# A change to a kernel

A Trainium2 kernel in Tile. Each change is traced through the code before it is run; then its result is given, and at the end why.

## The inputs

From the reference program:

~~~python
D_MODEL = 1024
BATCH = 1
SEQ = 256
DEPTH = 2
RWKV_HEADS = 8
RWKV_HEAD_DIM = 64
RWKV_WIDTH = RWKV_HEADS * RWKV_HEAD_DIM
DECAY_LORA = 64
ICLR_LORA = 64
GATE_LORA = 128
RWKV_GN_EPS = 64e-5
RWKV_COLS = 3 * RWKV_WIDTH + DECAY_LORA + ICLR_LORA + GATE_LORA
RWKV_SPLITS = (RWKV_WIDTH, 2 * RWKV_WIDTH, 3 * RWKV_WIDTH, 3 * RWKV_WIDTH + DECAY_LORA, 3 * RWKV_WIDTH + DECAY_LORA + ICLR_LORA)
NSA_Q_HEADS = 8
NSA_KV_HEADS = 2
NSA_GROUP = NSA_Q_HEADS // NSA_KV_HEADS
NSA_HEAD_DIM = 64
NSA_WIDTH = NSA_Q_HEADS * NSA_HEAD_DIM
CMP_STRIDE = 16
CMP_BLOCK = 2 * CMP_STRIDE
CMP_HIDDEN = 256
SEL_BLOCK = 64
SEL_TOPK = 16
WINDOW = 512
Q_BLOCK = 128
FORCE_SCORE = 1e4
NEG_INF = -1e30
ROPE_THETA = 500000.0
ROPE_DIM = NSA_HEAD_DIM // 4
KV_COLS = 6 * NSA_KV_HEADS * NSA_HEAD_DIM
NSA_GATE_COLS = 3 * NSA_Q_HEADS
MERGE_COLS = 2 * D_MODEL
IN_COLS = RWKV_COLS + NSA_WIDTH + KV_COLS + NSA_GATE_COLS + MERGE_COLS
N_EXPERTS = 16
N_GROUPS = 4
TOP_K = 2
D_EXPERT = 512
~~~

The reference program's inputs, by name, type and shape:

~~~text
x: float32 [1, 256, 1024]
c: float32 [1, 1024]
w_ada: float32 [2, 1024, 6144]
b_ada: float32 [2, 6144]
norm_g: float32 [2, 2, 1024]
w_in: float32 [2, 1024, 5144]
b_in: float32 [2, 5144]
rwkv_mu: float32 [2, 1792]
rwkv_w0: float32 [2, 512]
rwkv_w2: float32 [2, 64, 512]
rwkv_a0: float32 [2, 512]
rwkv_a2: float32 [2, 64, 512]
rwkv_g2: float32 [2, 128, 512]
rwkv_k_k: float32 [2, 512]
rwkv_k_a: float32 [2, 512]
rwkv_r_k: float32 [2, 8, 64]
rwkv_gn_g: float32 [2, 512]
rwkv_gn_b: float32 [2, 512]
qk_norm_g: float32 [2, 4, 64]
cmp_pos: float32 [2, 2, 32, 64]
cmp_w1: float32 [2, 2, 2048, 256]
cmp_w2: float32 [2, 2, 256, 64]
w_up_rwkv: float32 [2, 512, 1024]
w_up_nsa: float32 [2, 512, 1024]
w_out: float32 [2, 1024, 1024]
router_w: float32 [1024, 16]
router_b: float32 [16]
exp_w_gate: float32 [2, 16, 1024, 512]
exp_w_up: float32 [2, 16, 1024, 512]
exp_w_down: float32 [2, 16, 512, 1024]
~~~

## The kernel

This version passes the check below. Parts that the changes do not touch are left out, as marked.

~~~python
import itertools
import math
from contextlib import ExitStack, contextmanager
import numpy as np
import concourse.bass as bass
import concourse.tile as tile
from concourse import mybir
from concourse._compat import with_exitstack
F32 = mybir.dt.float32
F32R = mybir.dt.float32r
I32 = mybir.dt.int32
AF = mybir.ActivationFunctionType
ALU = mybir.AluOpType
AX = mybir.AxisListType
T = 256
D = 1024
L = 2
NK = D // 128
NE = 16
NPAIR = NE // 2
ORDER = (0, 1, 6, 7, 2, 3, 4, 5)
CAP = 64
LATER = 0
PW = (2,)
STEPS = "a p0 p1 a i0 a i1 k c0 a b p2 a i2 c1 h a p3 a i3 c2 a c3 a q z m4 r"
MS, MP, MQ = 0, 0, 0
XB = 4
RA_N, RB_N, RC_N = 3, 5, 6
NEG = -1e30
TINY = float(np.finfo(np.float32).tiny)
DEC = 0.5 * math.exp(-0.5)
GELU_C = math.sqrt(2.0 / math.pi)
MAGIC = float(0x5F3759DF)
V_ADA, V_NG, V_BIN, V_MU, V_W0, V_A0, V_KK, V_KA, V_RK, V_GNG, V_GNB, V_BM, V_C = (
    0, 48, 64, 78, 92, 96, 100, 104, 108, 112, 116, 120, 136)
NV = 144
C_ID, C_B64, C_TRI, C_SM, C_AM, C_CM, C_B8, C_LM = 0, 128, 256, 384, 640, 896, 1024, 1152
C_BM, C_DJ, C_IO, C_RM, C_LOW, C_COS, C_SIN, C_CC, C_CS, C_RI = (
    1536, 1552, 1560, 1816, 2072, 2088, 2104, 2120, 2128, 2136)
C_ST = 2138
NCST = 2170
R_B, R_G = 0, 1304
NR = 1304 + 256
M_WA, M_G2, M_C2, M_CP, M_WG = 0, 512, 1024, 1280, 1312
NM = 1312 + 192
def _rope(pos):
    inv = np.power(np.float32(500000.0), -np.arange(8, dtype=np.float32) * np.float32(2.0) / np.float32(16))
    ang = pos.astype(np.float32)[:, None] * inv[None, :].astype(np.float32)
    return np.cos(ang).astype(np.float32), np.sin(ang).astype(np.float32)
def _constants():
# ... lines 51 to 81 left out
    c[:32, C_CC:C_CC + 8] = np.tile(co, (2, 1))
    c[:32, C_CS:C_CS + 8] = np.tile(si, (2, 1))
# ... lines 84 to 88 left out
def tile_trunk(ctx: ExitStack, tc: tile.TileContext, a: dict, layers=L, dump=None):
    nc = tc.nc
    ve, ac, po, pe, sp = nc.vector, nc.scalar, nc.gpsimd, nc.tensor, nc.sync
    dump = dump or (lambda *x: None)
    cst = ctx.enter_context(tc.tile_pool(name="cst", bufs=1))
    ringa = ctx.enter_context(tc.tile_pool(name="ringa", bufs=RA_N, reuse_waits="tile"))
    ringd = ctx.enter_context(tc.tile_pool(name="ringd", bufs=1, reuse_waits="tile"))
    lay = ctx.enter_context(tc.tile_pool(name="lay", bufs=1))
    tn = ctx.enter_context(tc.tile_pool(name="tn", bufs=2))
    phase = {}
    def psum_phase(name, **bufs):
        if phase:
            phase["stack"].close()
        phase["stack"] = ExitStack()
        phase["pool"] = phase["stack"].enter_context(
            tc.tile_pool(name="ps" + name, bufs=2, space=bass.MemoryType.PSUM, reuse_waits="tile"))
        phase["bufs"] = bufs
    def ps(tag):
        return phase["pool"].tile([128, 512], F32, name="ps_" + tag, tag=tag, bufs=phase["bufs"][tag])
    C = cst.tile([128, NCST], F32, name="C")
    ac.dma_start(C[:, 0:128], a["cst"][:, 0:128])
    ident = C[:, C_ID:C_ID + 128]
    ones = cst.tile([128, 128], F32, name="ones")
    ve.memset(ones, 1.0)
    mhalf = cst.tile([128, 1], F32, name="mhalf")
    ve.memset(mhalf, -0.5)
    xT = cst.tile([128, NK, T], F32, name="xT")
    crow = cst.tile([128, D], F32, name="crow")
    rw = cst.tile([128, NK * NE + NE], F32, name="rw")
    @contextmanager
    def later(n):
        tc.cur_priority += n
        yield
        tc.cur_priority -= n
    def load(name, *idx, pool=None):
        w = (pool or ringa).tile([128, 2048], F32, name="w", tag="w")
        src = a[name]
        for i in idx:
            src = src[i]
        sp.dma_start(w, src)
        return w
    def rsqrt_n(x, n, pool, parts=128):
        it = pool.tile([128, n], I32, name="rs_i", tag=f"rs_i{n}")[:parts]
        h = pool.tile([128, n], F32, name="rs_h", tag=f"rs_h{n}")[:parts]
        t = pool.tile([128, n], F32, name="rs_t", tag=f"rs_t{n}")[:parts]
# ... lines 134 to 137 left out
        for i in range(3):
            ve.tensor_mul(t, y, y)
            ve.tensor_mul(t, t, h)
            y2 = pool.tile([128, n], F32, name="rs_y", tag=f"rs_y{n}_{i % 2}")[:parts]
            ve.scalar_tensor_tensor(y2, t, 1.5, y, op0=ALU.add, op1=ALU.mult)
            y = y2
        return y
    def rsqrt(x, n, pool, parts=128):
        if n not in PW:
            return rsqrt_n(x, n, pool, parts)
        y = pool.tile([128, n], F32, name="rs", tag=f"rs{n}")[:parts]
        po.tensor_tensor(y, x, mhalf[:parts].to_broadcast([parts, n]), op=ALU.pow)
        return y
    def bc(ap, shape):
        return ap.to_broadcast(shape)
    def load_vec(l):
        v = lay.tile([128, NV], F32, name="vec", tag="vec", bufs=2)
        ac.dma_start(v, a["vec"][l])
        return v
    def ada_begin(v):
        cs = lay.tile([128, NK], F32, name="cs", tag="cs")
        ac.activation(cs, v[:, V_C:V_C + 8], AF.Tanh, scale=0.5)
        ve.tensor_scalar(cs, cs, 0.5, 0.5, op0=ALU.mult, op1=ALU.add)
        ve.tensor_mul(cs, cs, v[:, V_C:V_C + 8])
        return cs
    def ada_piece(l, ci, mod, v):
        for r in range(2):
            w = load("ada", l, ci, r, pool=ringd).rearrange("p (j k) -> p j k", j=2)
            for j in range(2):
                o = 4 * ci + 2 * r + j
                ve.tensor_tensor_reduce(w[:, j, :], w[:, j, :], crow, 1.0, 0.0, op0=ALU.mult, op1=ALU.add,
                                        accum_out=mod[:, o:o + 1])
        ve.tensor_add(mod[:, ci * 4:ci * 4 + 4], mod[:, ci * 4:ci * 4 + 4], v[:, V_ADA + ci * 4:V_ADA + ci * 4 + 4])
    def sumsq(p, d, sq):
        ac.activation(sq, xT[:, d, :], AF.Square)
        for tt in range(2):
            pe.matmul(p[:, tt * 128:tt * 128 + 128], lhsT=sq[:, tt * 128:tt * 128 + 128], rhs=ones,
                      start=(d == 0 and tt == 0), stop=(d == NK - 1), skip_group_check=True)
    def norm_rs(p):
        ms = tn.tile([128, 2], F32, name="ms", tag="ms")
        ve.tensor_scalar(ms, p[:, 0:256:128], 1.0 / D, 1e-6, op0=ALU.mult, op1=ALU.add)
        return rsqrt(ms, 2, tn)
    def norm_gain(v, which, mod, sc0):
        G = tn.tile([128, NK], F32, name="ng", tag="ng")
        ve.scalar_tensor_tensor(G, mod[:, sc0:sc0 + 8], 1.0, v[:, V_NG + 8 * which:V_NG + 8 * which + 8],
                                op0=ALU.add, op1=ALU.mult)
        return G
    def rs_rows(rs):
        rx = tn.tile([128, 2, 128], F32, name="rx", tag="rx", bufs=1)
        ve.tensor_copy(rx, bc(rs.unsqueeze(2), [128, 2, 128]))
        pr = ps("tr")
        for tt in range(2):
            pe.transpose(pr[:, tt * 128:tt * 128 + 128], rx[:, tt, :], ident)
        r = lay.tile([128, T], F32, name="rsb", tag="rsb")
        ac.activation(r, pr[:, 0:T], AF.Copy)
        return r
    def norm_apply(hT, pr, G, mod, sh0):
        for k in range(NK):
            h = hT[:, k, 0:T]
            ve.scalar_tensor_tensor(h, xT[:, k, :], G[:, k:k + 1], pr[:, 0:T], op0=ALU.mult, op1=ALU.mult)
            ac.activation(h, h, AF.Identity, bias=mod[:, sh0 + k:sh0 + k + 1])
    def split(hi, lo, x):
        ac.activation(hi, x, AF.Copy)
        ve.tensor_sub(lo, x, hi.bitcast(F32))
    def split_w(pool, w):
        wh, wl = [pool.tile([128, NK, 128], F32R, name=f"w2{i}", tag=f"w2{i}") for i in range(2)]
        split(wh, wl, w)
        return wh, wl
    def mm3(out, w2, x2, ks=range(NK)):
        for k in ks:
            for i, j in ((0, 0), (1, 0), (0, 1)):
                pe.matmul(out, lhsT=w2[i][:, k, :], rhs=x2[j][:, k, :], start=(k == ks[0] and not (i or j)),
                          stop=(k == ks[-1] and j == 1), skip_group_check=True)
    persist = {}
    psum_phase("A0", mm=2, tr=2, rw=2, sq=1, rc=1)
    v = load_vec(0)
    sp.dma_start(xT, a["x"])
    cs = ada_begin(v)
    pss = ps("sq")
    for k in range(NK):
        sq = tn.tile([128, T], F32, name="nt1", tag="nt1")
        sumsq(pss, k, sq)
    persist["pr"] = rs_rows(norm_rs(pss))
    mod = lay.tile([128, 48], F32, name="mod", tag="mod", bufs=2)
    with tc.tile_pool(name="start", bufs=8, reuse_waits="tile") as start:
        csx = start.tile([128, NK, 32], F32, name="csx", tag="csx", bufs=1)
        ve.tensor_copy(csx, bc(cs.unsqueeze(2), [128, NK, 32]))
        part = start.tile([128, 1], F32, name="part", tag="part", bufs=1)
        ve.memset(part, 1.0 / 32)
        for ci in range(4):
            p = ps("mm")
            for r in range(2):
                w = load("ada0", ci, r, pool=start)
                for j in range(4):
                    pe.matmul(p[32 * j:32 * j + 32, :], lhsT=csx[:, 4 * r + j], rhs=w[:, 512 * j:512 * j + 512],
                              start=(r == 0), stop=(r == 1), skip_group_check=True)
            rows_ = start.tile([128, 512], F32, name="adar", tag="adar", bufs=2)
# ... lines 235 to 241 left out
    with tc.tile_pool(name="silu", bufs=1) as silu:
        t = silu.tile([128, D], F32, name="t")
# ... lines 244 to 247 left out
    for l in range(layers):
        mod, v = persist["mod"], persist["vec"]
        todo = [(l, ci, mod, v) for ci in range(4, 12)]
        if l + 1 < layers:
            mod2, v2 = lay.tile([128, 48], F32, name="mod", tag="mod", bufs=2), load_vec(l + 1)
            persist["mod"], persist["vec"] = mod2, v2
            todo += [(l + 1, ci, mod2, v2) for ci in range(4)]
        hT = lay.tile([128, NK, T + 1], F32, name="hT", tag="hT")
        norm_apply(hT, persist["pr"], norm_gain(v, 0, mod, 8), mod, 0)
        dump(f"h{l}", hT[:, :, 0:T])
        P = ExitStack()
        wk = P.enter_context(tc.tile_pool(name=f"wk{l}", bufs=1, reuse_waits="tile"))
        row = wk.tile([128, NR], F32, name="row")
        mis = wk.tile([128, NM], F32, name="mis")
# ... lines 262 to 266 left out
        hv = wk.tile([128, 8], F32, name="hv")
        ve.tensor_scalar(hv, v[:, V_W0:V_W0 + 8], 0.5, None, op0=ALU.mult)
        hka = wk.tile([128, 8], F32, name="hka")
        ve.tensor_scalar(hka[:, 0:4], v[:, V_KA:V_KA + 4], 0.5, None, op0=ALU.mult)
        ve.tensor_scalar(hka[:, 4:8], v[:, V_KA:V_KA + 4], -0.5, 1.0, op0=ALU.mult, op1=ALU.add)
        omu = wk.tile([128, 28], F32, name="omu")
        ve.tensor_scalar(omu[:, 0:14], v[:, V_MU:V_MU + 14], -1.0, 1.0, op0=ALU.mult, op1=ALU.add)
        ve.tensor_mul(omu[:, 14:28], omu[:, 0:14], v[:, V_BIN:V_BIN + 14])
        hbm = wk.tile([128, 16], F32, name="hbm")
        ve.tensor_scalar(hbm, v[:, V_BM:V_BM + 16], 0.5, None, op0=ALU.mult)
        yaT = wk.tile([128, 4, T], F32, name="yaT")
        ybT = wk.tile([128, 4, T], F32, name="ybT")
        win = persist.pop("win", {})
        def wcol(ci, l=l, win=win):
            if ci not in win:
                win[ci] = load("win", l, ci).rearrange("p (k n) -> p k n", k=NK)
            return win[ci]
        NA = ExitStack()
        nka = NA.enter_context(tc.tile_pool(name=f"nka{l}", bufs=1, reuse_waits="tile", side="right"))
        RP = ExitStack()
        rk3 = RP.enter_context(tc.tile_pool(name=f"ri{l}", bufs=1, reuse_waits="tile", side="right"))
        rk2 = RP.enter_context(tc.tile_pool(name=f"rk{l}", bufs=1, reuse_waits="tile", side="right"))
        RQ = ExitStack()
        rk1 = RQ.enter_context(tc.tile_pool(name=f"rp{l}", bufs=1, reuse_waits="tile"))
        def rt(shape, name, bufs=1, dt=F32):
            return (rk3 if name in ("Xs", "TT", "Tm", "Al") else rk2).tile([128] + shape, dt, name=name, tag=name, bufs=bufs)
        def rp(shape, name, bufs=1, dt=F32):
            return rk1.tile([128] + shape, dt, name=name, tag=name, bufs=bufs)
        def proj(col, j, out):
            ci, o = col
            w = wcol(ci)
            p = ps("mm")
            for k in range(NK):
                pe.matmul(p[:, 0:T], lhsT=w[:, k, o:o + 128], rhs=hT[:, k, 0:T], start=(k == 0), stop=(k == NK - 1))
            pb = rp([T + 1], "pb", 2)
            po.memset(pb[:, 0:1], 0.0)
            ac.activation(pb[:, 1:T + 1], p[:, 0:T], AF.Identity, bias=v[:, V_BIN + j:V_BIN + j + 1])
            t = rp([T], "pbt")
            ac.activation(t, p[:, 0:T], AF.Identity, scale=omu[:, j:j + 1], bias=omu[:, 14 + j:15 + j])
            ve.scalar_tensor_tensor(out, pb[:, 0:T], v[:, V_MU + j:V_MU + j + 1], t, op0=ALU.mult, op1=ALU.add)
# ... lines 307 to 309 left out
        TL = rp([2, T], "TL")
# ... lines 311 to 329 left out
        def prep(p):
# ... lines 331 to 348 left out
            GP = rt([4, 65], "GP", 2)
# ... lines 350 to 361 left out
            ve.tensor_scalar(s4, pss[:, 0:256:64], 1e-24, None, op0=ALU.max)
            rn = rsqrt(s4, 4, tn)
            rx = rp([T], "sq").rearrange("p (a d) -> p a d", a=4)
            ve.tensor_copy(rx, bc(rn.unsqueeze(2), [128, 4, 64]))
# ... lines 366 to 375 left out
            BK = rp([4, 128], "BK", 1)
# ... lines 377 to 379 left out
            AR, AT, RB = ARs[p % 2], ATs[p % 2], RBs[p % 2]
# ... lines 381 to 393 left out
            SC = rt([4, 256], "SC", 2)
# ... lines 395 to 407 left out
            UV = rt([4, 128], "UV", 2)
# ... lines 409 to 417 left out
        def inverse(p, AR, AT, RB, SC, UV, bkt, GP, gT, bon):
# ... lines 419 to 428 left out
            AB = rt([8, 4, 8], "AB", 1)
            ac.activation(AB.rearrange("p s c t -> p (s c t)"), pab[:, 0:256], AF.Copy)
            X = rt([4, 8], "X", 2)
# ... lines 432 to 436 left out
            TT = rt([4, 128], "TT", 2)
# ... lines 438 to 444 left out
            for li in range(3):
# ... lines 446 to 456 left out
                if li < 2:
                    Tm, TTn = rt([4, 128], "Tm", 2), rt([4, 128], "TT", 2)
                    ve.tensor_sub(TTn, TT, p24)
                    TT = TTn
# ... lines 461 to 463 left out
                    ac.activation(Tm.rearrange("p c n -> p (c n)"), p1, AF.Copy)
                else:
                    for h in range(2):
                        s = slice(64 * h, 64 * h + 64)
                        ve.tensor_sub(TTd[s], TT[s, :, s], p24[s, :, s])
            return TTd
        def chain(p, TTd, AR, AT, RB, SC, UV, bkt, GP, gT, bon):
            S = None
            pRY, pUS = ps("sq"), ps("rc")
            pR, pY = pRY[:, 0:256], pRY[:, 256:512]
            for c in range(4):
# ... lines 475 to 486 left out
                if c < 3:
# ... lines 488 to 492 left out
                    if c:
                        ve.tensor_add(Sn, S, pS[:, 0:64])
                        ve.tensor_scalar(Sn, Sn, GP[:, c, 64:65], None, op0=ALU.mult)
                    else:
                        ve.tensor_scalar(Sn, pS[:, 0:64], GP[:, c, 64:65], None, op0=ALU.mult)
                for h in range(2):
# ... lines 499 to 504 left out
                if c < 3:
                    S = Sn
# ... lines 507 to 516 left out
            ve.tensor_scalar(var, var, 1.0 / 64, 64e-5, op0=ALU.mult, op1=ALU.add)
            rstd = rsqrt(var, 4, tn)
            po.tensor_mul(yc, yc, rstd.unsqueeze(2).to_broadcast([128, 4, 64]))
            pyt = pUS[:, 256:512]
# ... lines 521 to 530 left out
        def ada_step():
            if todo:
                ada_piece(*todo.pop(0))
        merged = iter(range(16))
        def merges(n, h2=None):
            for j in itertools.islice(merged, n):
                w = wcol(12 + j // 2)
                p = ps("sq" if h2 and j % 3 == 2 else "mm")
                o = 128 * (j % 2)
                if h2:
                    mm3(p[:, 0:T], split_w(wsp, w[:, :, o:o + 128]), h2)
                else:
                    for k in range(NK):
                        pe.matmul(p[:, 0:T], lhsT=w[:, k, o:o + 128], rhs=hT[:, k, 0:T], start=(k == 0), stop=(k == NK - 1))
                ac.activation(mth[:, j, :], p[:, 0:T], AF.Tanh, scale=0.5, bias=hbm[:, j:j + 1])
        def nt(shape, name, bufs=1, dt=F32, pool=None):
            return (pool or nka).tile([128] + shape, dt, name=name, tag=name, bufs=bufs)
        QK = nt([2, 12, 64], "QK")
        KC = nt([2, 256], "KC")
        VS = nt([2, 2, 128], "VS")
        GT = nt([2, 24], "GT")
        def tok(tt, w, n, p, po_):
            for k in range(NK):
                pe.matmul(p[:, po_:po_ + n], lhsT=hT[:, k, tt * 128:tt * 128 + 128], rhs=w[:, k, 0:n],
                          start=(k == 0), stop=(k == NK - 1), skip_group_check=True)
        def rows2(o, n):
            return row[:, o:o + n].unsqueeze(1).to_broadcast([128, 2, n])
# ... lines 558 to 560 left out
        KCZ = nt([2, 32], "KCZ")
        VC = nt([4, 64], "VC")
        gv = row[:, R_G:R_G + 256].rearrange("p (i d) -> p i d", i=4)
        def rms_rope(x, parts, n, gains, cosv, sinv, name):
# ... lines 565 to 568 left out
            ve.tensor_scalar(ss, ss, 1.0 / 64, 1e-6, op0=ALU.mult, op1=ALU.add)
            rs = rsqrt(ss, n, tn, parts)
            ve.tensor_mul(x, x, rs.unsqueeze(2).to_broadcast([parts, n, 64]))
            for sl, g in gains:
                m = len(range(*sl.indices(n)))
                ve.tensor_mul(x[:, sl, :], x[:, sl, :], g.unsqueeze(1).to_broadcast([parts, m, 64]))
            t = nt([4, n, 8], name + "rt")[:parts]
# ... lines 576 to 582 left out
        def compressed():
            p = ps("mm")
            for tt in range(2):
                tok(tt, wcol(7), 256, p, 256 * tt)
            ve.tensor_add(KC, p.rearrange("p (a n) -> p a n", a=2), rows2(R_B, 256))
            p = ps("mm")
            for tt in range(2):
                tok(tt, wgt, 24, p, 24 * tt)
            ve.tensor_add(GT, p[:, 0:48].rearrange("p (a n) -> p a n", a=2), rows2(R_B + 1280, 24))
            ac.activation(GT, GT, AF.Tanh, scale=0.5)
            ve.tensor_scalar(GT, GT, 0.5, 0.5, op0=ALU.mult, op1=ALU.add)
        def blocks():
            for i in range(2):
# ... lines 596 to 604 left out
                for g in range(2):
                    for q in range(2):
                        src = kv4[64 * g:64 * g + 64, :, :, q]
                        e = ve if q == 0 else po
                        e.tensor_copy(blk[64 * q:64 * q + 64, 0:8, g, 0:15], src[:, :, 0:15])
                        e.tensor_copy(blk[64 * q:64 * q + 64, 8:16, g, 0:15], src[:, :, 1:16])
                ve.tensor_add(blk[:, :, :, 0:15], blk[:, :, :, 0:15],
                              cpos[:, i, :].unsqueeze(2).unsqueeze(3).to_broadcast([128, 16, 2, 15]))
        def project():
            for br in range(2):
                p = ps("mm")
                for tt in range(2):
                    tok(tt, wcol(8 + br), 256, p, 256 * tt)
# ... lines 618 to 621 left out
            for i in range(2):
                p = ps("mm")
                for tt in range(2):
                    tok(tt, wcol(10 + i), 256, p, 256 * tt)
                ve.tensor_add(QK[:, :, 4 * i:4 * i + 4, :].rearrange("p a h d -> p a (h d)"),
                              p.rearrange("p (a n) -> p a n", a=2), rows2(R_B + 768 + 256 * i, 256))
        def hidden_rows():
            for i in range(2):
                blk = blks[i]
                wc = [load("cmp", l, i, r).rearrange("p (k n) -> p k n", k=8) for r in range(2)]
                ph = ps("mm")
                for k in range(4):
                    for j in range(4):
# ... lines 635 to 671 left out
        def rotate():
            for tt in range(2):
                cv = C[:, C_COS + 8 * tt:C_COS + 8 * tt + 8].unsqueeze(1).to_broadcast([128, 12, 8])
                sv = C[:, C_SIN + 8 * tt:C_SIN + 8 * tt + 8].unsqueeze(1).to_broadcast([128, 12, 8])
                rms_rope(QK[:, tt], 128, 12, ((slice(0, 8), gv[:, 0]), (slice(8, 10), gv[:, 2]), (slice(10, 12), gv[:, 3])),
                         cv, sv, "q")
            for hp in range(0, 4, 2):
                p = ps("tr")
                for i in range(2):
                    for tt in range(2):
                        pe.transpose(p[:, i * 256 + tt * 128:i * 256 + tt * 128 + 128],
                                     QK[:, tt, 2 * (hp + i):2 * (hp + i) + 2, :].rearrange("p h d -> p (h d)"), ident)
                ac.activation(qT[:, hp:hp + 2, :].rearrange("p a t -> p (a t)"), p, AF.Copy)
        st, inv = {}, {}
        for step in STEPS.split():
            n = int(step[1:]) if step[1:] else 0
            if step[0] == "a":
                ada_step()
            elif step[0] == "p":
                st[n] = prep(n)
                if n == 1:
                    sp.dma_start(row, a["row"][l:l + 1, :].to_broadcast([128, NR]))
                    if l == 0:
                        sp.dma_start(rw, a["router"])
                if n == 3:
                    RQ.close()
                    mg = P.enter_context(tc.tile_pool(name=f"mg{l}", bufs=1, reuse_waits="tile"))
                    mth = mg.tile([128, 16, T], F32, name="mth")
            elif step[0] == "i":
                inv[n] = inverse(n, *st[n])
            elif step[0] == "c":
                chain(n, inv[n], *st[n])
            elif step[0] == "k":
                compressed()
            elif step[0] == "b":
                blocks()
            elif step[0] == "q":
                project()
            elif step[0] == "h":
                hidden_rows()
            elif step[0] == "z":
                compress()
            elif step[0] == "r":
                rotate()
            elif step[0] == "m":
                merges(n)
        dump(f"ya{l}", yaT)
        RP.close()
        wsp = P.enter_context(tc.tile_pool(name=f"wsp{l}", bufs=2, reuse_waits="tile"))
        HS = ExitStack()
        hsp = HS.enter_context(tc.tile_pool(name=f"hsp{l}", bufs=1, reuse_waits="tile"))
        h2 = [hsp.tile([128, NK, T], F32R, name=f"h2{i}") for i in range(2)]
        for k in range(NK):
            split(h2[0][:, k, :], h2[1][:, k, :], hT[:, k, 0:T])
        NP = ExitStack()
        nkb = NP.enter_context(tc.tile_pool(name=f"nkb{l}", bufs=1, reuse_waits="tile", side="right"))
        def nt(shape, name, bufs=1, dt=F32):
            return nkb.tile([128] + shape, dt, name=name, tag=name, bufs=bufs)
        merges(MQ, h2)
        KZ = nt([2, 2, 2, T], "KZ")
        PcT = nt([2, T], "PcT")
        po.memset(KZ, 0.0)
        p = ps("tr")
        for br in range(2):
            for tt in range(2):
                pe.transpose(p[:, br * 256 + tt * 128:br * 256 + tt * 128 + 128],
                             QK[:, tt, 8 + 2 * br:10 + 2 * br, :].rearrange("p h d -> p (h d)"), ident)
        pk = p.rearrange("p (b t) -> p b t", b=2)
        for g in range(2):
            ve.tensor_copy(KZ[0:64, g, 0], pk[64 * g:64 * g + 64])
            ac.activation(KZ[64:128, g, 1], pk[64 * g:64 * g + 64], AF.Copy)
        GT4 = GT.rearrange("p a (h b) -> p a h b", b=3)
        ppc = ps("tr")
        for qt in range(2):
            p = ps("tr")
            for h in range(8):
                pe.matmul(p[:, 32 * h:32 * h + 32], lhsT=qT[:, h // 2, qt * 128:qt * 128 + 128], rhs=KCZ[:, h % 2, :],
                          start=True, stop=True)
            sc = nt([2, 4, 32], "csc", 2)
            cm = C[:, C_CM + 64 * qt:C_CM + 64 * qt + 64].rearrange("p (g n) -> p g n", g=2).unsqueeze(2)
            ve.tensor_add(sc, p[:, 0:256].rearrange("p (g r n) -> p g r n", g=2, r=4), cm.to_broadcast([128, 2, 4, 32]))
            s8 = sc.rearrange("p g r n -> p (g r) n")
            mx = nt([8], "cmx")
            ve.tensor_reduce(mx, s8, axis=AX.X, op=ALU.max)
            ve.tensor_sub(s8, s8, mx.unsqueeze(2).to_broadcast([128, 8, 32]))
            ac.activation(s8, s8, AF.Exp, scale=0.125)
            sm_ = nt([8], "csm")
            ve.tensor_reduce(sm_, s8, axis=AX.X, op=ALU.add)
            ve.tensor_scalar(sm_, sm_, TINY, None, op0=ALU.max)
            ve.reciprocal(sm_, sm_)
            ve.scalar_tensor_tensor(sm_, sm_, C[:, C_RI + qt:C_RI + qt + 1], GT4[:, qt, :, 0], op0=ALU.mult, op1=ALU.mult)
            ve.tensor_mul(s8, s8, sm_.unsqueeze(2).to_broadcast([128, 8, 32]))
            for g in range(2):
                pe.transpose(ppc[:, g * 256 + qt * 128:g * 256 + qt * 128 + 128],
                             sc[:, g].rearrange("p r n -> p (r n)"), ident)
        ac.activation(PcT.rearrange("p g t -> p (g t)"), ppc, AF.Copy)
        for g in range(2):
            E = []
            for qt in range(2):
                n = 128 * (qt + 1)
                S_ = nt([4, 2, n], f"S{qt}", 2)
                mx = nt([4, 2], "mx", 2)
                am = C[:, C_AM + 128:C_AM + 256] if qt == 0 else C[:, C_AM:C_AM + 256]
                for r in range(4):
                    h = 4 * g + r
                    p = ps("rw" if r % 2 else "tr")
                    p3 = p[:, 0:2 * n].rearrange("p (b k) -> p b k", b=2)
                    pe.matmul(p3, lhsT=qT[:, h // 2, qt * 128:qt * 128 + 128], rhs=KZ[:, g, h % 2, :, 0:n],
# ... lines 780 to 785 left out
                for r in range(4):
                    for b in range(2):
                        ac.activation(S_[:, r, b, 0:n], S_[:, r, b, 0:n], AF.Exp, scale=0.125, bias=mx[:, r, b:b + 1],
                                      accum_out=sm_[:, r, b:b + 1])
                ve.tensor_scalar(sm_, sm_, TINY, None, op0=ALU.max)
                ve.reciprocal(sm_, sm_)
                ve.tensor_mul(sm_, sm_, GT4[:, qt, 4 * g:4 * g + 4, 1:3])
                for r in range(4):
                    for b in range(2):
                        ve.tensor_scalar(S_[:, r, b, 0:n], S_[:, r, b, 0:n], sm_[:, r, b:b + 1], None, op0=ALU.mult)
                E.append(S_)
                merges(MS, h2)
            for hp in range(2):
                merges(MP, h2)
                ada_step()
                pts = []
                for i in range(2):
                    r = 2 * hp + i
                    PT = nt([2, 384], "PT", 2)
                    for b in range(2):
                        p = ps("rw" if b else "tr")
                        pe.transpose(p[:, 0:128], E[0][:, r, b, 0:128], ident)
                        pe.transpose(p[:, 128:256], E[1][:, r, b, 0:128], ident)
                        pe.transpose(p[:, 256:384], E[1][:, r, b, 128:256], ident)
                        (ac.activation(PT[:, b, :], p[:, 0:384], AF.Copy) if b else
                         ve.tensor_copy(PT[:, b, :], p[:, 0:384]))
                    pts.append(PT)
                po_ = ps("rc")
                for b in range(2):
                    for i in range(2):
                        pe.matmul(po_[64 * i:64 * i + 64, 0:256], lhsT=VS[:, 0, b, 64 * g:64 * g + 64],
                                  rhs=pts[i][:, b, 0:256], start=(b == 0), stop=False, skip_group_check=True)
                    for i in range(2):
                        pe.matmul(po_[64 * i:64 * i + 64, 128:256], lhsT=VS[:, 1, b, 64 * g:64 * g + 64],
                                  rhs=pts[i][:, b, 256:384], start=False, stop=False, skip_group_check=True)
                for i in range(2):
                    pe.matmul(po_[64 * i:64 * i + 64, 0:256], lhsT=VC[:, 2 * hp + i, :], rhs=PcT[:, g, :],
                              start=False, stop=True, skip_group_check=True)
                ac.activation(ybT[:, 2 * g + hp, :], po_[:, 0:256], AF.Copy)
        dump(f"yb{l}", ybT)
        merges(16, h2)
        while todo:
            ada_step()
        HS.close()
        NP.close()
        NA.close()
        E_ = ExitStack()
        ringb = E_.enter_context(tc.tile_pool(name=f"ringb{l}", bufs=RB_N, reuse_waits="tile", side="right"))
        mx_ = P.enter_context(tc.tile_pool(name=f"mx{l}", bufs=1, reuse_waits="tile"))
        y2, m2 = [[mx_.tile([128, NK, T], F32R, name=f"{n}2{i}") for i in range(2)] for n in "ym"]
        gmh = wk.tile([128, NK], F32, name="gmh")
        ve.tensor_scalar(gmh, mod[:, 16:24], 0.5, None, op0=ALU.mult)
        wu = [load("up", l, i, pool=ringb).rearrange("p (k n) -> p k n", k=4) for i in range(4)]
        wo = [load("wout", l, q, pool=ringb).rearrange("p (k n) -> p k n", k=NK) for q in range(4)]
        chunks = [(2 * q + e, m, r) for q in ORDER for m in range(3) for r in range(2) for e in range(2)]
        loaded = {}
        slots = [ringa] * RA_N + [ringb] * RB_N + [ringd]
        first = len(slots)
        def fetch(upto):
            while len(loaded) < min(upto, len(chunks)):
                i = len(loaded)
                c = chunks[i]
                loaded[c] = load("exp", l, *c, pool=slots[i % len(slots)])
        fetch(first)
        for k in range(4):
            split(y2[0][:, k, :], y2[1][:, k, :], yaT[:, k, :])
            split(y2[0][:, 4 + k, :], y2[1][:, 4 + k, :], ybT[:, k, :])
        for j in range(NK):
            p = ps("mm")
            w2 = [wsp.tile([128, NK, 128], F32R, name=f"w2{i}", tag=f"w2{i}") for i in range(2)]
            for i in range(2):
                ks = slice(4 * i, 4 * i + 4)
                split(w2[0][:, ks], w2[1][:, ks], wu[2 * (j // 4) + i][:, :, (j % 4) * 128:(j % 4) * 128 + 128])
                mm3(p[:, i * 256:i * 256 + 256], w2, y2, range(4 * i, 4 * i + 4))
            m1, m = [mx_.tile([128, T], F32, name=f"m{i}", tag=f"m{i}", bufs=2) for i in range(2)]
            ve.scalar_tensor_tensor(m1, mth[:, 2 * j, :], 1.0, p[:, 0:256], op0=ALU.add, op1=ALU.mult)
            ve.scalar_tensor_tensor(m, mth[:, 2 * j + 1, :], 1.0, p[:, 256:512], op0=ALU.add, op1=ALU.mult)
            po.tensor_add(m, m, m1)
            split(m2[0][:, j, :], m2[1][:, j, :], m)
        G2 = norm_gain(v, 1, mod, 32)
        xg = lay.tile([128, NK, T + 1], F32, name="hT", tag="hT")
        ve.tensor_copy(xg[:, :, T], mod[:, 24:32])
        bg = E_.enter_context(tc.tile_pool(name=f"bg{l}", bufs=1, reuse_waits="tile", side="right"))
        ht = bg.tile([128, 2, D], F32, name="ht", tag="ht")
        pss, pL = ps("sq"), ps("rc")
        for d in range(NK):
            w = wo[d // 2]
            p = ps("mm")
            mm3(p[:, 0:T], split_w(wsp, w[:, :, (d % 2) * 128:(d % 2) * 128 + 128]), m2)
            ve.scalar_tensor_tensor(xT[:, d, :], p[:, 0:T], gmh[:, d:d + 1], xT[:, d, :], op0=ALU.mult, op1=ALU.add)
            sq = tn.tile([128, T], F32, name="nt1", tag="nt1")
            sumsq(pss, d, sq)
            ve.tensor_scalar(xg[:, d, 0:T], xT[:, d, :], G2[:, d:d + 1], None, op0=ALU.mult)
            pe.matmul(pL[0:16, 0:T + 1], lhsT=rw[:, 16 * d:16 * d + 16], rhs=xg[:, d, :], start=(d == 0), stop=(d == NK - 1))
            if d % 2:
                p = ps("tr")
                for i in range(2):
                    for tt in range(2):
                        pe.transpose(p[:, tt * 256 + i * 128:tt * 256 + i * 128 + 128],
                                     xg[:, d - 1 + i, tt * 128:tt * 128 + 128], ident)
                (ac.activation(ht[:, :, d * 128 - 128:d * 128 + 128], p.rearrange("p (a n) -> p a n", a=2), AF.Copy))
        P.close()
        dump(f"xm{l}", xT)
        mo = E_.enter_context(tc.tile_pool(name=f"mo{l}", bufs=1, reuse_waits="tile"))
        def mt(shape, name, bufs=1, dt=F32):
            return mo.tile([128] + shape, dt, name=name, tag=name, bufs=bufs)
        gfh = mt([NK], "gfh")
        ve.tensor_scalar(gfh, mod[:, 40:48], 0.5, None, op0=ALU.mult)
        rs = norm_rs(pss)
        lg = mt([384], "lg")
        ve.tensor_copy(lg[0:16, 0:T], pL[0:16, 0:T])
        ve.tensor_copy(lg[0:16, T:384], pL[0:16, T:T + 1].to_broadcast([16, 128]))
        pl = ps("tr")
        for i in range(3):
            pe.transpose(pl[:, 16 * i:16 * i + 16], lg[0:16, 128 * i:128 * i + 128], ident[0:16, 0:16])
        lb = mt([16], "lb")
        ac.activation(lb, pl[:, 32:48], AF.Copy)
        sco = mt([2, 16], "sco")
        for tt in range(2):
            ve.scalar_tensor_tensor(sco[:, tt], pl[:, 16 * tt:16 * tt + 16], rs[:, tt:tt + 1], lb, op0=ALU.mult, op1=ALU.add)
        ac.activation(sco, sco, AF.Tanh, scale=0.5)
        ve.tensor_scalar(sco, sco, 0.5, 0.5, op0=ALU.mult, op1=ALU.add)
        hth = mt([2, D], "hth", dt=F32R)
        htl = lay.tile([128, NK, T + 1], F32R, name="htl", tag="hT").rearrange("p k t -> p (k t)")[:, 0:2 * D].rearrange(
            "p (a n) -> p a n", a=2)
        for tt in range(2):
            ac.activation(hth[:, tt], ht[:, tt], AF.Copy, scale=rs[:, tt:tt + 1])
            ac.activation(ht[:, tt], ht[:, tt], AF.Copy, scale=rs[:, tt:tt + 1])
            po.tensor_sub(htl[:, tt], ht[:, tt], hth[:, tt].bitcast(F32))
        ssc = mt([2, 16], "ssc")
        ve.tensor_add(ssc, sco, rw[:, 128:144].unsqueeze(1).to_broadcast([128, 2, 16]))
        g8 = ssc.rearrange("p a (g i) -> p (a g) i", i=4)
        pr6 = mt([8, 6], "pr6")
        ve.tensor_add(pr6[:, :, 0:3], g8[:, :, 0:3], g8[:, :, 1:4])
        ve.tensor_add(pr6[:, :, 3:5], g8[:, :, 0:2], g8[:, :, 2:4])
        ve.tensor_add(pr6[:, :, 5:6], g8[:, :, 0:1], g8[:, :, 3:4])
        gs = mt([2, 4], "gs")
        ve.tensor_reduce(gs.rearrange("p a g -> p (a g)"), pr6, axis=AX.X, op=ALU.max)
        def ranks(x, m, name):
            xi, xj = x.unsqueeze(3).to_broadcast([128, m, 4, 4]), x.unsqueeze(2).to_broadcast([128, m, 4, 4])
            gt, eq = mt([m, 4, 4], name + "gt"), mt([m, 4, 4], name + "eq")
            ve.tensor_tensor(gt, xj, xi, op=ALU.is_gt)
            ve.tensor_tensor(eq, xj, xi, op=ALU.is_equal)
            low = C[:, C_LOW:C_LOW + 16].rearrange("p (i j) -> p i j", i=4).unsqueeze(1).to_broadcast([128, m, 4, 4])
            ve.tensor_mul(eq, eq, low)
            ve.tensor_add(gt, gt, eq)
            r = mt([m, 4], name + "rk")
            ve.tensor_reduce(r, gt, axis=AX.X, op=ALU.add)
            return r
        gr = ranks(gs, 2, "g")
# ... lines 936 to 962 left out
        cnt = [nc.values_load(cni[0:1, 16 + q:17 + q], min_val=0, max_val=T) for q in range(NPAIR)]
        psum_phase(f"M{l}", mm=4, tr=2, rw=2)
        OH, OW = mt([2, 256], "OH", dt=F32R), mt([2, 2, 64], "OW")
        ohTs, ohTx = [mt([T], f"ohT{i}", dt=F32R) for i in range(2)], mt([2, T], "ohTx", dt=F32R)
# ... lines 967 to 970 left out
        xeB = bg.tile([128, 2, D], F32, name="xeB", tag="ht").rearrange("p a n -> p (a n)").rearrange("p (k t) -> p k t", k=NK)
        xes = [xeA, xeB]
        iota = C[:, C_IO:C_IO + 256]
        def gather(xe):
            for kq in range(4):
                p = ps("rw")
                for k in range(2):
                    kk_ = 2 * kq + k
                    for i, h in enumerate((hth, htl)):
                        for tt in range(2):
                            pe.matmul(p[:, k * 256:k * 256 + 256], lhsT=h[:, tt, kk_ * 128:kk_ * 128 + 128], rhs=OH[:, tt],
                                      start=(i == 0 and tt == 0), stop=(i == 1 and tt == 1), skip_group_check=True)
                for k in range(2):
                    kk_ = 2 * kq + k
                    ac.activation(xe[:, kk_, 0:T], p[:, k * 256:k * 256 + 256], AF.Identity, bias=mod[:, 24 + kk_:25 + kk_])
        def gather4(e0, xe):
            for tt in range(2):
                ve.tensor_tensor(OH[:, tt].rearrange("p (e s) -> p e s", e=4),
                                 iota[:, 0:64].unsqueeze(1).to_broadcast([128, 4, 64]),
                                 rkp[:, tt, e0:e0 + 4].unsqueeze(2).to_broadcast([128, 4, 64]), op=ALU.is_equal)
            gather(xe)
        def places(cols, sw, put):
            for tt in range(2):
                for i, (e, s0) in enumerate(cols):
                    ve.tensor_scalar(OW[:, tt, i], iota[:, s0:s0 + 64], rkp[:, tt, e:e + 1], wt[:, tt, e:e + 1],
                                     op0=ALU.is_equal, op1=ALU.mult)
            pw = ps("tr")
            for tt in range(2):
                pe.transpose(pw[:, tt * 128:tt * 128 + 128], OW[:, tt].rearrange("p e s -> p (e s)"), ident)
            ve.tensor_reduce(sw, pw[:, 0:T], axis=AX.X, op=ALU.add)
            for out, sl in put:
                ve.tensor_scalar(out, pw[sl, 0:T], 0.0, None, op0=ALU.is_gt)
        def gated(p_g, p_u, sw, parts):
            h = hs[0:parts]
            ac.activation(h, p_g, AF.Tanh, scale=0.5)
            ve.scalar_tensor_tensor(h, h, 1.0, p_g, op0=ALU.add, op1=ALU.mult)
            ve.scalar_tensor_tensor(h, p_u, sw[0:parts], h, op0=ALU.mult, op1=ALU.mult)
            p = ps("tr")
            for f in range(4):
                pe.transpose(p[:, f * parts:f * parts + parts], h[:, f * 128:f * 128 + 128], ident[0:parts, 0:parts])
            hsT = hsTs[parts == 64]
            ac.activation(hsT.rearrange("p f s -> p (f s)"), p[:, 0:4 * parts], AF.Copy)
            return hsT
        def split_y(p, o):
            split(yh[:, o:o + 512], yl[:, o:o + 512], p)
        def scatter(cols, pss=None):
            for dj in range(0, NK, 2):
                p = ps("rw")
                for i in range(2):
                    o, ohT = cols[dj + i]
                    for j, y in enumerate((yh, yl)):
                        pe.matmul(p[:, i * 256:i * 256 + 256], lhsT=y[:, o:o + 128], rhs=ohT, start=(j == 0), stop=(j == 1),
                                  skip_group_check=True)
                for i in range(2):
                    d = dj + i
                    ve.scalar_tensor_tensor(xT[:, d, :], p[:, i * 256:i * 256 + 256], gfh[:, d:d + 1], xT[:, d, :],
                                            op0=ALU.mult, op1=ALU.add)
                    if pss is not None:
                        sumsq(pss, d, tn.tile([128, T], F32, name="nt1", tag="nt1"))
        def hidden(i):
            e0, xe = 2 * ORDER[i], xes[(i // 2) % 2]
            pg, pu = ps("mm"), ps("mm")
            for m, p in ((0, pg), (1, pu)):
                for k in range(NK):
                    for e in range(2):
                        w = loaded[e0 + e, m, k // 4].rearrange("p (k n) -> p k n", k=4)
                        o = 128 * (i % 2) + 64 * e
                        pe.matmul(p[64 * e:64 * e + 64, :], lhsT=xe[:, k, o:o + 64], rhs=w[:, k % 4, :],
                                  start=(k == 0), stop=(k == NK - 1), skip_group_check=True)
            return gated(pg, pu, sws[i % 2], 128)
        def down(i, hsT):
            e0 = 2 * ORDER[i]
            p2 = [ps("mm"), ps("mm")]
            for f in range(4):
                for n in range(2):
                    for e in range(2):
                        w = loaded[e0 + e, 2, f // 2].rearrange("p (k n) -> p k n", k=2)
                        pe.matmul(p2[n][64 * e:64 * e + 64, :], lhsT=hsT[:, f, 64 * e:64 * e + 64],
                                  rhs=w[:, f % 2, n * 512:n * 512 + 512], start=(f == 0), stop=(f == 3), skip_group_check=True)
            for n in range(2):
                split_y(p2[n], 512 * n)
        def extra(i, xe, again=False):
            for e in (2 * ORDER[i], 2 * ORDER[i] + 1):
                n = nc.values_load(cni[0:1, e:e + 1], min_val=0, max_val=T)
                with tc.If(n > CAP):
                    wl = {(m, r): load("exp", l, e, m, r, pool=ringc) if again else loaded[e, m, r]
                          for m in range(3) for r in range(2)}
                    for tt in range(2):
                        ve.tensor_scalar(OH[:, tt], iota, rkp[:, tt, e:e + 1], None, op0=ALU.is_equal)
                    gather(xe)
                    def block(b):
                        po.memset(ohTx.bitcast(F32), 0.0)
                        lo, hi = slice(0, 64), slice(64, 128)
                        places(((e, 64 * b), (e, 64 * b)), sws[2], ((ohTx[lo, 0], lo), (ohTx[hi, 1], hi)))
                        p = ps("mm")
                        for k in range(NK):
                            for m in range(2):
                                w = wl[m, k // 4].rearrange("p (k n) -> p k n", k=4)
                                pe.matmul(p[64 * m:64 * m + 64, :], lhsT=xe[:, k, 64 * b:64 * b + 64], rhs=w[:, k % 4, :],
                                          start=(k == 0), stop=(k == NK - 1), skip_group_check=True)
                        hsT = gated(p[0:64], p[64:128], sws[2], 64)
                        p = ps("mm")
                        for f in range(4):
                            w = wl[2, f // 2].rearrange("p (k n) -> p k n", k=2)
                            for m in range(2):
                                pe.matmul(p[64 * m:64 * m + 64, :], lhsT=hsT[:, f, :], rhs=w[:, f % 2, 512 * m:512 * m + 512],
                                          start=(f == 0), stop=(f == 3), skip_group_check=True)
                        split_y(p, 0)
                        scatter([(128 * (d % 4), ohTx[:, d // 4]) for d in range(NK)])
                    block(1)
                    with tc.If(n > 2 * CAP):
                        block(2)
                        block(3)
        def prepare(i):
            q = ORDER[i]
            places(((2 * q, 0), (2 * q + 1, 0)), sws[i % 2], ((ohTs[i % 2], slice(0, 128)),))
        ringc = E_.enter_context(tc.tile_pool(name=f"ringc{l}", bufs=RC_N, reuse_waits="tile"))
        slots = slots + [ringc] * RC_N
        nring = len(slots)
        gather4(2 * ORDER[0], xes[0])
        prepare(0)
        fetch(nring)
        for i in range(NPAIR):
            last = i == NPAIR - 1
            other = xes[1 - (i // 2) % 2]
            hsT = hidden(i)
            fetch(12 * i + nring + 8 * (i == 0))
            if last and l + 1 < layers:
                persist["win"] = {ci: load("win", l + 1, ci).rearrange("p (k n) -> p k n", k=NK) for ci in range(RA_N)}
            if i:
                with tc.If(cnt[ORDER[i]] > CAP):
                    extra(i, other)
            if last:
                with tc.If(cnt[ORDER[0]] > CAP):
                    extra(0, other, again=True)
            fetch(12 * i + 8 + nring)
            down(i, hsT)
            fetch(12 * i + 12 + nring)
            if not last:
                if i % 2:
                    gather4(2 * ORDER[i + 1], other)
                prepare(i + 1)
            cols = [(128 * d, ohTs[i % 2]) for d in range(NK)]
            if last and l + 1 < layers:
                pss = ps("mm")
                scatter(cols, pss)
                persist["pr"] = rs_rows(norm_rs(pss))
            else:
                scatter(cols)
        E_.close()
        if l + 1 < layers:
            psum_phase(f"A{l + 1}", mm=2, tr=2, rw=2, sq=1, rc=1)
        dump(f"xo{l}", xT)
    sp.dma_start(a["out"], xT)
    phase["stack"].close()
def _layout(inp):
    f = {k: np.asarray(v) for k, v in inp.items()}
    r = {}
    r["x"] = f["x"][0].T.reshape(NK, 128, T).transpose(1, 0, 2)
    def col(v, n):
        return v.reshape(n, 128).T
    vec, rows, mis, win, cmpw, up, out = [], [], [], [], [], [], []
    for l in range(L):
        b = f["b_in"][l]
        bm = b[3096:].reshape(2, 8, 128).transpose(1, 0, 2).reshape(16, 128)
        vec.append(np.concatenate([
            col(f["b_ada"][l], 48), col(f["norm_g"][l].reshape(-1), 16), col(b[:1792], 14), col(f["rwkv_mu"][l], 14),
            col(f["rwkv_w0"][l], 4), col(f["rwkv_a0"][l], 4), col(f["rwkv_k_k"][l], 4), col(f["rwkv_k_a"][l], 4),
            col(f["rwkv_r_k"][l].reshape(-1), 4), col(f["rwkv_gn_g"][l], 4), col(f["rwkv_gn_b"][l], 4), bm.T,
            col(f["c"][0], 8)], axis=1))
# ... lines 1141 to 1162 left out
    r["router"] = np.concatenate([f["router_w"].reshape(NK, 128, NE).transpose(1, 0, 2).reshape(128, NK * NE),
                                  np.broadcast_to(f["router_b"], (128, NE))], axis=1)
    r["exp"] = np.stack([f["exp_w_gate"].reshape(L, NE, 2, 4, 128, 512).transpose(0, 1, 2, 4, 3, 5).reshape(L, NE, 2, 128, 2048),
                         f["exp_w_up"].reshape(L, NE, 2, 4, 128, 512).transpose(0, 1, 2, 4, 3, 5).reshape(L, NE, 2, 128, 2048),
                         f["exp_w_down"].reshape(L, NE, 2, 2, 128, D).transpose(0, 1, 2, 4, 3, 5).reshape(L, NE, 2, 128, 2048)],
# ... lines 1168 to 1170 left out
def kernel(**inputs):
# ... lines 1172 to 1175 left out
    a = {k[3:]: nc.dram_tensor(k, v.shape, mybir.dt.from_np(v.dtype), kind="ExternalInput").ap() for k, v in arrays.items()}
    w_out = a.pop("out")
    a["wout"] = w_out
    a["out"] = nc.dram_tensor("y", (128, NK, T), F32, kind="ExternalOutput").ap()
# ... lines 1180 to 1185 left out
~~~

## The check

Each version is built for the chip and then run in the instruction-level simulator with its race detector on. The run must end, and the outputs must be finite and agree with the reference within bounds. A version can fail by a data race, a semaphore race, a deadlock, NaN or inf, wrong values, a read of memory that it has not written, or a refusal by the build. The simulator fills memory that was never written with NaN and refuses most reads of bytes that still belong to an earlier tile. Tile gives a tile its slot at its first write; tiles of one tag take their slots in the order in which the code first writes them, while other ready work may be reordered; a deadlock over slots is found when the kernel is built.

## Change 1, to the kernel above

~~~diff
--- before.py
+++ after.py
@@ -717,8 +717,8 @@
                 merges(n)
         dump(f"ya{l}", yaT)
         RP.close()
-        wsp = P.enter_context(tc.tile_pool(name=f"wsp{l}", bufs=2, reuse_waits="tile"))
         HS = ExitStack()
+        wsp = HS.enter_context(tc.tile_pool(name=f"wsp{l}", bufs=2, reuse_waits="tile"))
         hsp = HS.enter_context(tc.tile_pool(name=f"hsp{l}", bufs=1, reuse_waits="tile"))
         h2 = [hsp.tile([128, NK, T], F32R, name=f"h2{i}") for i in range(2)]
         for k in range(NK):
@@ -831,22 +831,24 @@
         NA.close()
         E_ = ExitStack()
         ringb = E_.enter_context(tc.tile_pool(name=f"ringb{l}", bufs=RB_N, reuse_waits="tile", side="right"))
+        bg = E_.enter_context(tc.tile_pool(name=f"bg{l}", bufs=1, reuse_waits="tile", side="right"))
+        U = ExitStack()
+        wsp = U.enter_context(tc.tile_pool(name=f"wsu{l}", bufs=2, reuse_waits="tile", side="right"))
+        mm_ = U.enter_context(tc.tile_pool(name=f"mm{l}", bufs=1, reuse_waits="tile", side="right"))
         mx_ = P.enter_context(tc.tile_pool(name=f"mx{l}", bufs=1, reuse_waits="tile"))
-        y2, m2 = [[mx_.tile([128, NK, T], F32R, name=f"{n}2{i}") for i in range(2)] for n in "ym"]
-        gmh = wk.tile([128, NK], F32, name="gmh")
+        y2, m2 = [[p_.tile([128, NK, T], F32R, name=f"{n}2{i}") for i in range(2)] for n, p_ in (("y", mx_), ("m", mm_))]
+        gmh = tn.tile([128, NK], F32, name="gmh", tag="gmh")
         ve.tensor_scalar(gmh, mod[:, 16:24], 0.5, None, op0=ALU.mult)
         wu = [load("up", l, i, pool=ringb).rearrange("p (k n) -> p k n", k=4) for i in range(4)]
         wo = [load("wout", l, q, pool=ringb).rearrange("p (k n) -> p k n", k=NK) for q in range(4)]
         chunks = [(2 * q + e, m, r) for q in ORDER for m in range(3) for r in range(2) for e in range(2)]
         loaded = {}
-        slots = [ringa] * RA_N + [ringb] * RB_N + [ringd]
-        first = len(slots)
+        slots = []
         def fetch(upto):
             while len(loaded) < min(upto, len(chunks)):
                 i = len(loaded)
                 c = chunks[i]
                 loaded[c] = load("exp", l, *c, pool=slots[i % len(slots)])
-        fetch(first)
         for k in range(4):
             split(y2[0][:, k, :], y2[1][:, k, :], yaT[:, k, :])
             split(y2[0][:, 4 + k, :], y2[1][:, 4 + k, :], ybT[:, k, :])
@@ -862,10 +864,14 @@
             ve.scalar_tensor_tensor(m, mth[:, 2 * j + 1, :], 1.0, p[:, 256:512], op0=ALU.add, op1=ALU.mult)
             po.tensor_add(m, m, m1)
             split(m2[0][:, j, :], m2[1][:, j, :], m)
+        P.close()
+        ringc = E_.enter_context(tc.tile_pool(name=f"ringc{l}", bufs=RC_N, reuse_waits="tile"))
+        slots += [ringa] * RA_N + [ringd] + [ringc] * RC_N + [ringb] * RB_N
+        nring = len(slots)
+        fetch(nring)
         G2 = norm_gain(v, 1, mod, 32)
         xg = lay.tile([128, NK, T + 1], F32, name="hT", tag="hT")
         ve.tensor_copy(xg[:, :, T], mod[:, 24:32])
-        bg = E_.enter_context(tc.tile_pool(name=f"bg{l}", bufs=1, reuse_waits="tile", side="right"))
         ht = bg.tile([128, 2, D], F32, name="ht", tag="ht")
         pss, pL = ps("sq"), ps("rc")
         for d in range(NK):
@@ -884,7 +890,7 @@
                         pe.transpose(p[:, tt * 256 + i * 128:tt * 256 + i * 128 + 128],
                                      xg[:, d - 1 + i, tt * 128:tt * 128 + 128], ident)
                 (ac.activation(ht[:, :, d * 128 - 128:d * 128 + 128], p.rearrange("p (a n) -> p a n", a=2), AF.Copy))
-        P.close()
+        U.close()
         dump(f"xm{l}", xT)
         mo = E_.enter_context(tc.tile_pool(name=f"mo{l}", bufs=1, reuse_waits="tile"))
         def mt(shape, name, bufs=1, dt=F32):
@@ -1053,8 +1059,8 @@
             for e in (2 * ORDER[i], 2 * ORDER[i] + 1):
                 n = nc.values_load(cni[0:1, e:e + 1], min_val=0, max_val=T)
                 with tc.If(n > CAP):
-                    wl = {(m, r): load("exp", l, e, m, r, pool=ringc) if again else loaded[e, m, r]
-                          for m in range(3) for r in range(2)}
+                    wl = {(m, r): load("exp", l, e, m, r, pool=ringb if m or r else ringc) if again else
+                          loaded[e, m, r] for m in range(3) for r in range(2)}
                     for tt in range(2):
                         ve.tensor_scalar(OH[:, tt], iota, rkp[:, tt, e:e + 1], None, op0=ALU.is_equal)
                     gather(xe)
@@ -1084,12 +1090,8 @@
         def prepare(i):
             q = ORDER[i]
             places(((2 * q, 0), (2 * q + 1, 0)), sws[i % 2], ((ohTs[i % 2], slice(0, 128)),))
-        ringc = E_.enter_context(tc.tile_pool(name=f"ringc{l}", bufs=RC_N, reuse_waits="tile"))
-        slots = slots + [ringc] * RC_N
-        nring = len(slots)
         gather4(2 * ORDER[0], xes[0])
         prepare(0)
-        fetch(nring)
         for i in range(NPAIR):
             last = i == NPAIR - 1
             other = xes[1 - (i // 2) % 2]
~~~

### Trace

1. The diff, hunk by hunk.
- Hunk 1: `wsp{l}` moves from `P` to `HS`, still below `hsp`.
- Hunk 2, pools: `bg` opens earlier on the right. A new stack `U` holds `wsu` (new `wsp`) and `mm` on the right. `m2` moves to `mm_`, `y2` stays in `mx_`, and `gmh` moves from `wk` to `tn`. `slots` starts empty and the early `fetch(first)` goes.
- Hunk 3: `P.close()` follows the up-projection. `ringc` opens on the left, `slots` becomes a,d,c,b, and `fetch(nring)` runs. The old `bg` line goes.
- Hunk 4: `U.close()` replaces `P.close()`.
- Hunk 5: the reloads of `extra(0, again=True)` take `ringb`, except (0,0), which takes `ringc`.
- Hunk 6: the old `ringc`, `slots` and `fetch(nring)` lines go.

2. Pool nesting. The left stack before the change point is cst, ringa, ringd, lay, tn, wk, mg (`RQ` closed at p3), then wsp, hsp. `HS.close()` pops hsp then wsp, leaving mg on top; `mx_` then goes onto `P`. `P.close()` pops mx, mg, wk, all topmost on the left. ringc and mo follow. On the right, after nkb and nka close, the order is ringb, bg, wsu, mm. `U.close()` pops mm, wsu. `E_` unwinds mo, ringc, bg, ringb, each the top of its side. No out-of-order pop exists.

3. Does anything read a `P` tile after the early close? The later d loop uses `wo` (ringb), `m2` (mm_), the `w2` tiles of `wsp` (wsu), `gmh` (tn), `xT`, `G2`, `rw`, `xg`, `ht`, `sq`, `ones` and `ident`, beside PSUM tiles. `mth`, `y2`, `m1`, `m`, `yaT`, `ybT` are read only in or before the j loop, which ends above `P.close()`. `row`, `hbm`, `omu` and `mis` serve attention and merges, and `merges(16, h2)` is earlier. The move of `gmh` is precisely what makes the close legal.

4. The name `wsp`. `merges` reads it by closure when called. Its `h2` calls (`MQ`, `MS`, `MP`, 16) all run between the `HS` assignment and `HS.close()`. The `m4` step has `h2=None` and never touches it. After rebinding, the j loop's `wsp.tile(... tag=f"w2{i}")` and `split_w(wsp, ...)` use the open wsu. In layer 1 the name still points at layer 0's closed pool until hunk 1's line rebinds it, before any use.

5. Writers of moved tiles. `m2[0][:, j, :]` and `m2[1][:, j, :]` are written for j=0..7 by `split`, and `mm3` reads all eight k in the d loop. `gmh` is written whole by `ve.tensor_scalar(gmh, mod[:, 16:24], ...)`. `w2` halves: `split(w2[0][:, ks], ...)` for i=0 writes k 0..3, and mm3 reads range(0,4); i=1 writes and reads 4..7. Operand types and engines are unchanged.

6. Space. At the old peak of this phase (bg open, `P` open) the pieces were wk, mg, wsp 2·2·4096=16384, mx 36864, ringb 40960, bg 8192. Now they are wk, mg, mx 36864−16384=20480, wsu 16384, mm 16384, ringb 40960, bg 8192. Those sums agree; `gmh` leaves wk (32) and enters tn twice (64), a net 32 bytes. The absolute sum, with cst about 22088, ringa 24576, ringd 8192, lay 10816, tn about 5000, wk about 20700 and mth 16384, is about 210100 against about 212,800, so it is near. Part of tn depends on lines left out (a call of rms_rope), so the exact byte total cannot be formed, but a growth of 32 bytes leaves that margin.

7. The d loop now holds ringc too: about 70700 for the left base, 49152 for ringc, 81920 on the right, about 201800. This is below the limit, since `P` has gone. Once U closes, mo coexists with ringc, ringb and bg, the same set as before, plus 64 bytes. Attention also grows by 64 bytes; its total includes left-out tiles and is not formed.

8. Ring order at the first fetch. ringb receives wu0..3, wo0 in five slots. wo1..3 take the slots of wu0..2 after their j uses. Chunks 10..14 follow: chunk 10 takes wu3's slot, chunk 11 wo0's, 12..14 those of wo1..3, freed by the d loop. Does placing these loads before the d loop lock? The d loop's needs, wo0..3, precede them in the tag order, and nothing in the d loop needs chunks 10..14. Chunks 0..2 need ringa's last `win` tiles, freed by the finished merges. Chunk 3 needs ringd, whose ada pieces are all issued by the end of `while todo`. Chunks 4..9 need old `P` memory, whose accessors end with the j loop. No edge goes back.

9. Is the ring reuse in the expert loop shifted? `nring` = 3+1+6+5 = 15, as before. Chunk n replaces n−15. Trip 0: after `hidden(0)`, `fetch(23)` replaces chunks 0..7, its gate and up chunks, and `extra(0)` is not taken there. Trip 3: `fetch(51)` replaces up to 35, pair 2's last; `fetch(59)` after `extra(3)` replaces up to 43, the last gate/up chunk; `fetch(63)` after `down(3)` replaces 47. Trip 6: `fetch(95)` and then 96 finish the list. Moduli are unaffected by which pool owns a slot, as each pool stands in `slots` as often as it has bufs.

10. Last trip, the sharpest place. Chunks 92..95 are still wanted by `down(7)`, which comes after `extra(0, again=True)`. 92%15=2 is ringa, 93→3 ringd, 94→4 and 95→5 the first two ringc slots. Remaining ringc occupants are 81,82,83 (pair 6, finished by `down(6)`) and 84 (pair 7 gate, finished by `hidden(7)` and `extra(7)`). ringb holds 85..89, also gate/up of pair 7. Each expert's reload takes one ringc tile and five ringb tiles: two ringc tiles over both experts, against four reusable slots; the next in ring order are those of 81 and 82. Five ringb tiles exactly fit, and the second expert's five follow the first If's end. Thus no reload waits on `down(7)`. Six ringc reloads would have run into 94; the `m or r` choice avoids that.

11. The `win` loads of layer 1: three ringa tiles, occupants 90, 91, 92. The third waits for `down(7)`, yet stands before `extra(0)` in the code. Could it block the SP reloads? The slot is given at first write and other ready work may go ahead, so this load is placed after chunk 92's release while the reloads, in other pools, are ready. The old slot order also put 92 in ringa, so this edge is not new.

12. Remaining names. `first` has no other reader. `slots +=` mutates the list that `fetch` closes over, before its first call. `nring` and `ringc` exist before the trips and before `extra` runs. PSUM tags, `pss` and `pL` are untouched; the new pools have no manual semaphores.

13. Weighing: the riskiest new access is the `again` reload into ringb/ringc while chunks 92..95 live. The line `pool=ringb if m or r else ringc` closes it by the slot count of step 10. Left over is the tight space, which grows by only 32 to 64 bytes. Forecast: the version should pass, with a small residue for a space refusal or a slot deadlock.

Verdict before the run: it passes the check (chance of passing: 86 in 100).

### Result

The version passed the check.

## Why change 1 passed

A near version deadlocked:

~~~text
DeadlockException: Deadlock detected!
Tile w_9877 (needed by I-9878, InstDMACopy from kernel.py::128) is waiting for a slot of tag 'w' (without tag= or offset=, a tile's tag is its name) of pool 'ringd' (bufs=1); all of that tag's slots are held by w_8367.
Tile w_9078 (needed by I-9062, BassTileConditionalBlock from kernel.py::1106) is waiting for a slot of tag 'w' (without tag= or offset=, a tile's tag is its name) of pool 'ringc0' (bufs=6); only 2 of that tag's slots are held (by w_8369, w_8393), but this control-flow block can't start until as many are free as its body uses.
[cut]
~~~

From that version to this one:

~~~diff
--- before.py
+++ after.py
@@ -1060,6 +1060,6 @@
                 n = nc.values_load(cni[0:1, e:e + 1], min_val=0, max_val=T)
                 with tc.If(n > CAP):
-                    wl = {(m, r): load("exp", l, e, m, r, pool=ringc) if again else loaded[e, m, r]
-                          for m in range(3) for r in range(2)}
+                    wl = {(m, r): load("exp", l, e, m, r, pool=ringb if m or r else ringc) if again else
+                          loaded[e, m, r] for m in range(3) for r in range(2)}
                     for tt in range(2):
                         ve.tensor_scalar(OH[:, tt], iota, rkp[:, tt, e:e + 1], None, op0=ALU.is_equal)
~~~

The riskiest place is the last trip: `extra(0, other, again=True)` stands before `down(7)`, so the chunks `down(7)` reads are still held. With `nring` = 15 and the order ringa 3, ringd 1, ringc 6, ringb 5, chunk 92 lies in ringa, 93 in ringd, and 94 and 95 in ringc.

The near version loaded all six reloads of an expert into ringc, which has six slots. The diff shows the six, and the message reports that the block waits for 'ringc0' (bufs=6), where "only 2 of that tag's slots are held (by w_8369, w_8393), but this control-flow block can't start until as many are free as its body uses". Those two are likely chunks 94 and 95, and w_8367 in ringd likely chunk 93; the message does not say which chunks they are. Their reader `down(7)` follows the block in the code, and its `ps("mm")` tiles come after the block's in tag order, so neither can go first.

`pool=ringb if m or r else ringc` meets it. Each expert takes one ringc slot, with four free, and five ringb slots, whose occupants 85 to 89 are pair 7 gate and up chunks already read by `hidden(7)` and `extra(7)`.

On a chip. No chip run of this version is shown, and a pass in the simulator leaves that open.

The trace in hindsight. The forecast was right. Step 10 decided it: its slot count holds on recount (92 to slot 2, 94 and 95 to slots 4 and 5, 81 to 84 reusable, 85 to 89 in ringb), and it named the line that the near version lacks. It counted slot by slot; the message is stricter, since the block waits before its first load.

Step 3 is false in "The move of `gmh` is precisely what makes the close legal": the d loop also reads `m2` and allocates from `wsp`, and the change moves both out of `P` too (to `mm_` and to `wsu`). Step 7 is false in "Attention also grows by 64 bytes": tn gains 64 there but wk, open at the same time, loses 32, so the net is 32, as in step 6.

Step 6 rested in part on left-out lines for tn, and step 11 on the scheduler letting other ready work pass. The pass settles both doubts: space sufficed and no slot cycle arose.

To carry over. When a change moves ring slots or reloads tiles inside a control-flow block, count per tag of each pool the slots the block's whole body needs against those free before it starts, leaving out slots whose readers come after the block and cannot go first.
